# A change to a kernel

A Trainium2 kernel in raw Bass. Each change is traced through the code before it is run; then its result is given, and at the end why.

## The inputs

From the reference program:

~~~python
D_MODEL = 1024
BATCH = 1
SEQ = 1024
DEPTH = 2
DEC_BATCH = 1
DEC_SEQ = 32
PAST_LEN = 256
CHUNK = 64
Q_BLOCK = 128
N_A_LAYERS = DEPTH // 2
N_B_LAYERS = DEPTH - N_A_LAYERS
ALPHA = (2.0 * DEPTH) ** 0.25
BETA = (8.0 * DEPTH) ** -0.25
LN_EPS = 1e-5
RMS_EPS = 1e-6
GDN_HEADS = 8
GDN_DK = 128
GDN_DV = 128
GDN_CONV = 4
GDN_QK = GDN_HEADS * GDN_DK
GDN_V = GDN_HEADS * GDN_DV
GDN_CONV_CH = 2 * GDN_QK + GDN_V
GDN_PROJ = 2 * GDN_QK + 2 * GDN_V + 2 * GDN_HEADS
MLA_HEADS = 8
MLA_NOPE = 128
MLA_ROPE = 64
MLA_V = 128
MLA_KV_LORA = 256
MLA_Q_LORA = 384
ROPE_THETA = 10000.0
MLA_SCALE = (MLA_NOPE + MLA_ROPE) ** -0.5
D_FF = 2816
FFN_CONV = 3
kernel_name = 'hybrid_gdn_mla_streaming_step'
~~~

The reference program's inputs, by name, type and shape:

~~~text
x_prompt: float32 [1, 1024, 1024]
x_sample: float32 [1, 32, 1024]
c_prompt: float32 [1, 1024]
c_sample: float32 [1, 1024]
state_gdn: float32 [1, 1, 8, 128, 128]
state_gdn_conv: float32 [1, 1, 3, 3072]
state_ffn_conv: float32 [1, 2, 2, 5632]
cache_ckv: float32 [1, 256, 256]
cache_kpe: float32 [1, 256, 64]
ada_w: float32 [4, 1024, 3072]
ada_b: float32 [4, 3072]
ln_g: float32 [4, 1024]
ln_b: float32 [4, 1024]
gdn_w_in: float32 [1, 1024, 4112]
gdn_conv_w: float32 [1, 4, 3072]
gdn_a_log: float32 [1, 8]
gdn_dt_bias: float32 [1, 8]
gdn_norm_g: float32 [1, 128]
gdn_w_out: float32 [1, 1024, 1024]
kv_w_down: float32 [1024, 320]
kv_norm_g: float32 [256]
kv_w_up: float32 [256, 2048]
mla_w_dq: float32 [1, 1024, 384]
mla_q_norm_g: float32 [1, 384]
mla_w_uq: float32 [1, 384, 1536]
mla_w_out: float32 [1, 1024, 1024]
ffn_w_in: float32 [2, 1024, 5632]
ffn_b_in: float32 [2, 5632]
ffn_conv_w: float32 [2, 3, 5632]
ffn_conv_b: float32 [2, 5632]
ffn_w_down: float32 [2, 2816, 1024]
~~~

## The kernel

This version passes the check below. Parts that the changes do not touch are left out, as marked.

~~~python
import math
from contextlib import ExitStack
import concourse.bass as bass
from concourse import mybir
D = 1024
KB = D // 128
SEQ, DEC, PAST = 1024, 32, 256
GAP = 4
SAM = SEQ + GAP
T = SAM + DEC
CHS = [(0, 354), (354, 354), (708, 352)]
NCH = len(CHS)
CW = 354
HEADS = 8
GT = SEQ // 128
QKVB = 24
ZB = 8
# ... lines 18 to 27 left out
S_A = 0
S_AB = QKVB + ZB - 2
S_WO = S_A + QKVB + ZB + 1
# ... lines 31 to 40 left out
P_LNG = P_ADAB + NSUB * ADAM
# ... lines 42 to 52 left out
C_ID, C_ONE, C_CUM, C_EPSI, C_NEG, C_SELC, C_ROT, C_MASK = range(8)
# ... lines 54 to 89 left out
def build(nc, xT, cT, cB, ws, wada0, wada, par, cst, s0, cs, msk, pckv, pkpe, y, o_gdn, o_gcv, s_gdn, o_fcv, o_ckv, o_kpe):
# ... lines 91 to 94 left out
    with ctx:
# ... lines 96 to 116 left out
        PAR = sb("PAR", [128, NPAR])
        CST = sb("CST", [128, NCST, 128])
# ... lines 119 to 124 left out
        HH_AT = here[0]
# ... lines 126 to 129 left out
        ident = CST[:, C_ID, :]
# ... lines 131 to 148 left out
        ADS, = phase_memory(HH_AT, [("ADS", [2, D], fp32)])
# ... lines 150 to 205 left out
        QPE, QT, KT0, KT1, PR0, PR1, OH0, QPX, SMX, VT = phase_memory(HH_AT, [
            ("QPE", [128, HEADS // 2, T], fp32), ("QT", [128, T], fp32), ("KT0", [128, KEYS], fp32), ("KT1", [128, KEYS], fp32),
            ("PR0", [128, SEQ], fp32), ("PR1", [128, SEQ], fp32), ("OH0", [128, T], fp32),
            ("QPX", [128, T], fp32), ("SMX", [128, 4, GT + 1], fp32), ("VT", [128, 11, 512], fp32)])
# ... lines 210 to 215 left out
        SQM, RSM = phase_memory(FREE, [("SQM", [128, 2, 3, CW], fp32), ("RSM", [128, 2, CW], fp32)])
        SQK, = phase_memory(FREE, [("SQK", [128, 3, LB, CW], fp32)])
        QLH_AT = LAT_AT + 8 * LB * KPAD + r32(4 * KEYS)
# ... lines 219 to 225 stand in the diff
        raw_ld = [sem(f"raw_ld{n}") for n in range(2)]
        hi_done, lo_done = sem("hi_done"), sem("lo_done")
        ws_begun = sem("ws_begun")
# ... lines 229 to 231 left out
        ada0_row, ada0_sb = sem("ada0_row"), sem("ada0_sb")
        ada_ld = [sem(f"ada_ld{n}") for n in range(6)]
        ada0_ps, cb_ld, cb_rdy, ada_ch, ada_sum = sem("ada0_ps"), sem("cb_ld"), sem("cb_rdy"), sem("ada_ch"), sem("ada_sum")
# ... lines 235 to 242 left out
        up_done, up_ev = sem("up_done"), sem("up_ev")
# ... lines 244 to 257 left out
        ab_ps, gx, bg_rdy, s0_ld, g_ini, rs_ch, uf_rdy = (sem(n) for n in ("ab_ps", "gx", "bg_rdy", "s0_ld", "g_ini", "rs_ch", "uf_rdy"))
# ... lines 259 to 264 left out
        ks_ps, r_rdy, ur_ps, w_rdy, sn_ps, oo_ps, oo_rdy, s_rdy = (sem(n) for n in (
            "ks_ps", "r_rdy", "ur_ps", "w_rdy", "sn_ps", "oo_ps", "oo_rdy", "s_rdy"))
        def need(e, s, count):
            e.wait_ge(s, count + CREDIT.get(s, 0))
            if not isinstance(count, int) and e.engine == mybir.EngineType.Pool:
# ... lines 270 to 278 stand in the diff
            e.tensor_tensor(WL[u][:, :], RAW[:, u, :], WH[u][:, :].bitcast(fp32), ALU.subtract).then_inc(lo_done, 1)
        def three(e, out, w, c, mh, ml, first, last, begins=False):
            mm = e.matmul(out, WH[w][:, c:c + 128], mh, start=first, stop=False)
            if begins:
                mm.then_inc(ws_begun, 1)
            e.matmul(out, WH[w][:, c:c + 128], ml, start=False, stop=False)
            return e.matmul(out, WL[w][:, c:c + 128], mh, start=False, stop=last)
        def dense(e, n, u, g, gu, ready=None, kb=KB, mh=None, ml=None, c=0, begins=True, rows=None):
            need(e, hi_done, n + 1)
            need(e, lo_done, n + 1)
            for ch, (c0, cw) in enumerate(CHS):
                if ready:
                    ready(ch)
                need(e, up_ev, group_at(g - 2, ch))
                for k in range(kb):
                    if rows:
# ... lines 295 to 297 left out
                mm.then_inc(up_done, 1)
# ... lines 299 to 330 left out
        def dense_chunk(e, n, u, g, gu, ch, begins, mh=None, ml=None, rows=None):
# ... lines 332 to 341 left out
            mm.then_inc(up_done, 1)
# ... lines 343 to 363 left out
        def pe_mean(e, q, ch):
# ... lines 365 to 368 left out
            if ch == 2 and q < 3:
                mm.then_inc(ws_begun, 1)
            e.matmul(PS[:, ch, 0:cw], con(C_ONE), X[:, KB - 1, c0:c0 + cw], start=False, stop=True).then_inc(mean_ps, 1)
# ... lines 372 to 403 left out
        def act_rstd(a, q, ch):
            cw = CHS[ch][1]
            a.wait_ge(var_ps, 3 * q + ch + 1)
            a.activation(LN_R[q][ch][:, 0:cw], PS[:, 3 + ch, 0:cw], ACT.Ln, scale=1.0 / D, bias=EPS[:, 0:1]).then_inc(std_rdy, 1)
            a.wait_ge(std_rdy, 6 * q + 2 * ch + 1)
            a.activation(LN_R[q][ch][:, 0:cw], LN_R[q][ch][:, 0:cw], ACT.Exp, scale=-0.5).then_inc(std_rdy, 1)
# ... lines 410 to 420 left out
        def act_affine(a, q, ch):
# ... lines 422 to 424 left out
            for b in range(KB):
# ... lines 426 to 430 left out
                else:
                    ins = a.activation(X[:, b, c0:c0 + cw], X[:, b, c0:c0 + cw], ACT.Identity,
                                       scale=PAR[:, P_LNG + KB * q + b:P_LNG + KB * q + b + 1], bias=bias)
# ... lines 434 to 455 left out
        def pool_sum(p, q, m, ch):
# ... lines 457 to 472 left out
            p.tensor_tensor(out, a if m == 1 else out, b, ALU.add).then_inc(sum_rdy, 1)
# ... lines 474 to 482 left out
        def vec_center(v, q, ch, b):
# ... lines 484 to 487 left out
            v.scalar_tensor_tensor(X[:, b:b + 2, c0:c0 + cw], PS[:, ch, 0:cw].unsqueeze(1).to_broadcast([128, 2, cw]), -1.0 / D,
                                   X[:, b:b + 2, c0:c0 + cw], ALU.mult, ALU.add).then_inc(cen_rdy, 1)
# ... lines 490 to 515 left out
        def vec_tail(v, q, update, groups, cut, first=iter(())):
# ... lines 517 to 542 left out
            split_lo(v, n + 1, (n + 1) % 2)
# ... lines 544 to 548 left out
        def pe_ada(e):
            for j in range(2):
# ... lines 551 to 553 left out
                mm.then_inc(ada0_row, 1)
            e.wait_ge(par_ld, 32)
            for m in range(KB):
                if m % 4 == 0:
# ... lines 558 to 567 stand in the diff
                if j % 2 == 0:
                    v.wait_ge(ada0r_ld[j // 2], 32)
                for st in range(2):
                    if j or st:
                        v.wait_ge(ada0_sum, 2 * j + st)
                    v.tensor_tensor_reduce(out=PS[:, B_ADA:B_ADA + 2, :].rearrange("p b c -> p (b c)"), in0=AD0R[j][:, :], in1=CB[:, st, :],
                                           scale=1.0, scalar=0.0, op0=ALU.mult, op1=ALU.add,
# ... lines 575 to 578 left out
            v.scalar_tensor_tensor(ADA[:, 0, KB:2 * KB, :], ADA[:, 0, KB:2 * KB, :], 1.0, b[:, KB:, :], ALU.add, ALU.add).then_inc(ada_done, 1)
            v.wait_ge(ada0_ps, 1)
            v.tensor_tensor(ADA[:, 0, 0:KB, :], PS[:, B_AB, 0:2 * KB].rearrange("p (m c) -> p m c", c=2), b[:, 0:KB, :], ALU.add).then_inc(ada_done, 1)
# ... lines 582 to 610 left out
        def pe_ada_gate(e, n):
# ... lines 612 to 617 left out
            if n % 2:
                mm.then_inc(ada0_row, 1)
        def pe_ada_columns(e):
            e.wait_ge(uf_rdy, 2)
            for m in range(KB):
                if m % 4 == 0:
                    e.wait_ge(ada0_sb, 2 + m // 4 + 1)
                mm = e.transpose(PS[:, 2, 2 * m:2 * m + 2], ADGS[0:2, 128 * m:128 * m + 128], CST[0:2, C_ID, 0:2])
            mm.then_inc(ada0_ps, 1)
        def act_ada_gate(a):
            for j in range(2):
                a.wait_ge(ada0_row, 2 + j + 1)
                a.activation(ADGS[:, 512 * j:512 * j + 512], PS[0:2, FB_ + j, :], ACT.Copy).then_inc(ada0_sb, 1)
        def vec_ada_gate(v):
            v.wait_ge(ada0_ps, 2)
            b = PAR[:, P_ADAB + 2 * KB:P_ADAB + ADAM].unsqueeze(2).to_broadcast([128, KB, 2])
            v.tensor_tensor(ADA[:, 0, 2 * KB:, :], PS[:, 2, 0:2 * KB].rearrange("p (m c) -> p m c", c=2), b, ALU.add).then_inc(ada_done, 1)
            v.wait_ge(ada_done, ADA_LGB + 3)
            v.tensor_scalar(ADA[:, 0, 2 * KB:, :], ADA[:, 0, 2 * KB:, :], 1.0, None, ALU.add).then_inc(ada_done, 1)
            v.wait_ge(ada_done, ADA_LGB + 4)
        def vec_ada_constants(v, s, e):
            v.tensor_scalar(ADA[:, s:e, KB:2 * KB, :], ADA[:, s:e, KB:2 * KB, :], 1.0, 1.0 / ALPHA, ALU.add, ALU.mult).then_inc(ada_done, 1)
            v.tensor_scalar(ADA[:, s:e, 2 * KB:, :], ADA[:, s:e, 2 * KB:, :], 1.0, None, ALU.add).then_inc(ada_done, 1)
# ... lines 641 to 649 left out
            for mode, q, sub in uses:
                v.tensor_tensor(LGB[:, mode, 1], LGB[:, mode, 1], ADA[:, sub, 0:KB, :], ALU.add).then_inc(ada_done, 1)
        ADA_LGB = 10
        def ada_of(n, z):
            return (3 * n - QKVB, 3) if z else (2 * n, 2)
        def load_ada(e, n, u, z, newest=2):
            m, k = ada_of(n, z)
# ... lines 657 to 665 stand in the diff
                    if st:
                        need(v, ada_ch, m + q + 1)
                    else:
                        need(v, ada_used, m + q)
# ... lines 670 to 675 stand in the diff
        def tb(hs, ch):
            return (TBQ[0], TB, TBQ[1])[ch] if hs == 3 else (TB, TBA, TBB)[ch]
        def act_hin_chunk(a, hs):
            def hin(ch):
                c0, cw = CHS[ch]
                a.wait_ge(tmp_rdy, tmp_count(hs, ch))
                if hs == 3:
                    need(a, up_done, 3 * (G_M + LB) + ch + 1)
                a.activation(HH[:, :, c0:c0 + cw], tb(hs, ch)[:, :, 0:cw], ACT.Copy).then_inc(hh_rdy, 1)
            return hin
        def make_hin(e, s, hs, ch):
            c0, cw = CHS[ch]
            out = tb(hs, ch)
            if s is None:
# ... lines 690 to 719 left out
        def con(m, P=128, M=128):
            return CST[0:P, m, 0:M]
# ... lines 722 to 754 left out
        def pe_tn(e, i, n):
            P = TP[i]
            U = UU[i % 2]
            for g in G2:
                e.wait_ge(u_rdy, uv(i, n, g))
# ... lines 760 to 767 stand in the diff
                    out = PS[0:P, 2 + g, (h % 4) * 128:(h % 4) * 128 + P]
                    if n < TL[i] - 1:
                        mm = e.matmul(out, U[0:P, h, 0:P], PP[0:P, h, 0:P], start=True, stop=True)
# ... lines 771 to 773 left out
        def pe_to_tokens(e, i, src, b, done):
            P = TP[i]
            for g in G2:
                for h in heads(g):
                    mm = e.transpose(PS[0:P, b + g, (h % 4) * 128:(h % 4) * 128 + 128], src[:, h, 0:P], ident)
# ... lines 779 to 795 left out
        def pe_gb(e):
            P = TP[0]
            e.wait_ge(gb_rdy, 1)
            for g in G2:
                for h in heads(g):
                    mm = e.matmul(PS[:, FB_ + g, (h % 4) * 128:(h % 4) * 128 + P], SQ[1][0:P, h, :], con(C_CUM, P, P), start=True, stop=True)
                mm.then_inc(gb_ps, 1)
        def pe_mask(e):
            P = TP[0]
            for g in G2:
                e.wait_ge(eg_rdy, g + 1)
                for h in heads(g):
                    out = PS[0:P, FB_ + g, (h % 4) * 128:(h % 4) * 128 + P]
                    e.matmul(out, SQ[1][0:P, h, 0:P], con(C_CUM, P, P), start=True, stop=False)
# ... lines 810 to 816 stand in the diff
                for h in heads(g):
                    mm = e.matmul(PS[0:P, b + g, (h % 4) * 128:(h % 4) * 128 + P], KF[i % 3][:, h, 0:P], rhs[:, h, 0:P], start=True, stop=True)
                mm.then_inc(done, 1)
# ... lines 820 to 822 left out
        def pe_kq(e, i):
            if i == 0:
                e.wait_ge(gam_rdy, 8)
            elif i == 1:
                e.wait_ge(ada0_sb, 4)
# ... lines 828 to 939 left out
        def act_pp(a, i, n, g):
# ... lines 941 to 943 left out
            a.activation(grp(PP, g, P)[:, :, 0:P], bank(g, P, P), ACT.Copy).then_inc(pp_rdy, 1)
# ... lines 945 to 949 left out
        def act_kd(a, i):
            P = TP[i]
            past(a, sn_ps, 2 * (i - 2))
            for h in range(HEADS):
                ins = a.activation(KD[i % 3][0:P, h, :], PS[0:P, FA + h // 4, (h % 4) * 128:(h % 4) * 128 + 128], ACT.Identity,
                                   scale=EKD[0:P, 8 * i + h:8 * i + h + 1])
                if h % 4 == 3:
# ... lines 957 to 963 stand in the diff
            if i:
                a.wait_ge(gb_ld, 16 * i)
                a.activation(SQ[0][:, :, 0:P], GB[:, :, 0:P], ACT.Exp).then_inc(eg_rdy, 2)
                return
            for g in G2:
                a.wait_ge(gb_ps, g + 1)
                a.activation(grp(SQ[0], g)[:, :, 0:P], bank(FB_ + g, 128, P), ACT.Exp).then_inc(eg_rdy, 1)
# ... lines 971 to 979 left out
        def act_gam(a, i, g):
# ... lines 981 to 987 left out
            for h in heads(g):
                src = GB[0:P, h, 0:P] if i else PS[0:P, FB_ + g, (h % 4) * 128:(h % 4) * 128 + P]
                a.activation(GAM[0:P, h, 0:P], src, ACT.Exp,
                             bias=GCN[0:P, 8 * i + h:8 * i + h + 1]).then_inc(gam_rdy, 1)
        def act_vb(a, i):
# ... lines 993 to 997 left out
            for g in G2:
                a.wait_ge(t1v_ps, 2 * i + g + 1)
                for h in heads(g):
                    ins = a.activation(VB[i % 2][0:P, h, :], PS[0:P, FA + g, (h % 4) * 128:(h % 4) * 128 + 128], ACT.Identity,
                                       scale=NN[0:P, 8 * i + h:8 * i + h + 1])
                ins.then_inc(vb_rdy, 1)
        def act_w(a, i, g):
            P = TP[i]
            a.wait_ge(ur_ps, 2 * i + g + 1)
            for h in heads(g):
                ins = a.activation(VB[i % 2][0:P, h, :], PS[0:P, FB_ + g, (h % 4) * 128:(h % 4) * 128 + 128], ACT.Identity,
                                   scale=RHO[0:P, 8 * i + h:8 * i + h + 1])
            ins.then_inc(w_rdy, 1)
        def act_out(a, i):
# ... lines 1012 to 1018 left out
            a.activation(OB[i % 2][0:P, :, :], two(FA, P), ACT.Copy).then_inc(oo_rdy, 1)
# ... lines 1020 to 1030 left out
        def act_out_upper(a, ch, half):
# ... lines 1032 to 1036 left out
            a.activation(HL[:, b, c0:c0 + cw], OUTT[:, b, c0:c0 + cw], ACT.Copy).then_inc(oh_rdy, 1)
        def act_gdn(a):
# ... lines 1039 to 1086 left out
            act_squares_out(a, LAST - 1)
            act_out_upper(a, 0, 0)
            act_out_upper(a, 0, 1)
            split_hi(a, S_WO, S_WO % 2)
            act_w(a, LAST, 0)
            act_w(a, LAST, 1)
            act_out_upper(a, 1, 0)
            act_out(a, LAST)
            act_squares_out(a, LAST)
            act_out_upper(a, 1, 1)
            a.wait_ge(s_rdy, 2 * GT + 2)
            a.dma_start(o_gdn, SP0[:, :, :]).then_inc(out_done, 16)
            split_hi(a, S_WO + 1, (S_WO + 1) % 2)
            act_out_upper(a, 2, 0)
            act_out_upper(a, 2, 1)
            a.wait_ge(out_done, 48)
        def vec_red(v, i, m):
            P = TP[i]
            v.wait_ge((sqq_rdy, sqk_rdy)[m], i + 1)
            v.tensor_reduce(SSA[0:P, 16 * i + 8 * m:16 * i + 8 * m + 8], SQ[1 - m][0:P, :, :], AX.X, ALU.add).then_inc((ssq_rdy, ssk_rdy)[m], 1)
        def vec_rho(v, i):
# ... lines 1108 to 1111 left out
            v.tensor_scalar(SSE[0:P, :], SSA[0:P, 16 * i + 8:16 * i + 16], RMS_EPS, None, ALU.add).then_inc(rs_ch, 1)
# ... lines 1113 to 1115 left out
            v.tensor_tensor(RHO[0:P, c], RHO[0:P, c], BETAG[0:P, i, 8:16], ALU.mult).then_inc(rho_rdy, 1)
# ... lines 1117 to 1180 left out
        def vec_so(v, i):
# ... lines 1182 to 1184 left out
            v.scalar_tensor_tensor(r, SSA[0:P, 16 * i:16 * i + 8], 128.0 * 128.0 * RMS_EPS, SSO[0:P, 8 * i:8 * i + 8],
                                   ALU.mult, ALU.add).then_inc(sv_rdy, 1)
            v.wait_ge(sv_rdy, 2 * i + 1)
            v.tensor_scalar(r, r, 1.0 / 128, 128.0 * RMS_EPS * RMS_EPS, ALU.mult, ALU.add).then_inc(sv_rdy, 1)
# ... lines 1189 to 1257 left out
        def pool_gb(p):
            P = TP[0]
            p.tensor_copy(SQ[1][0:P, :, :], BETAG[0:P, 0, 0:8].unsqueeze(2).to_broadcast([P, 8, 128])).then_inc(gb_rdy, 1)
        def pool_gm(p, i):
            P = TP[i]
            p.wait_ge(eg_rdy, 2 * i + 2)
            p.tensor_tensor(GB[0:P, :, 0:P], GB[0:P, :, 0:P], con(C_NEG, P, P).unsqueeze(1).to_broadcast([P, 8, P]), ALU.add).then_inc(gb_rdy, 1)
# ... lines 1265 to 1268 left out
        def pool_mask(p, i, n):
# ... lines 1270 to 1278 left out
            p.tensor_tensor(AM[x % 3][0:P, :, 0:P], M1[i % 2][0:P, :, 0:P],
                            con(C_MASK + n, P, P).unsqueeze(1).to_broadcast([P, 8, P]), ALU.mult).then_inc(am_rdy, 1)
# ... lines 1281 to 1291 left out
        def pool_gdn(p):
# ... lines 1293 to 1299 left out
            for i in range(GT + 1):
# ... lines 1301 to 1316 left out
                    pool_qe(p, a)
                if i == 1:
                    p.wait_ge(z_ld, 16)
                    p.memset(OUTT[:, :, SEQ:SAM], 0.0).then_inc(gap_rdy, 1)
            pool_ro(p, LAST - 1)
            split_lo(p, S_WO, S_WO % 2)
            pool_ro(p, LAST)
        def act_split_run(a, n0, n):
            for q in range(n):
                split_hi(a, n0 + q, (n0 + q) % 2)
        def pool_split_run(p, n0, n):
            for q in range(n):
                split_lo(p, n0 + q, (n0 + q) % 2)
        def pe_proj(e, q, n0, g0, ready):
# ... lines 1331 to 1339 left out
            for m in range(2 if q == 0 else 0, KB - 2):
                dense(e, n0 + m, (n0 + m) % 2, g0 + m, (g0 + m) % 2, None, KB, mh, ml, rows=ready if m == 0 else None)
# ... lines 1342 to 1344 left out
        def vec_proj(v, q, s, g0):
            def update(m, ch):
                c0, cw = CHS[ch]
                need(v, up_done, group_at(g0 + m, ch))
                for a, w, st in pieces(c0, cw):
                    ins = v.scalar_tensor_tensor(X[:, m, a:a + w], PS[:, 3 * ((g0 + m) % 2) + ch, a - c0:a - c0 + w],
                                                 ADA[:, s, 2 * KB + m, st:st + 1], X[:, m, a:a + w], ALU.mult, ALU.add)
                ins.then_inc(up_ev, 1)
# ... lines 1353 to 1357 left out
                for ch in range(NCH):
                    update(m, ch)
            vec_tail(v, q, lambda ch, i: update(KB - 2 + i, ch), 2, 1)
        def pool_proj(p, q, n0):
            for m in range(1, KB):
                split_lo(p, n0 + m, (n0 + m) % 2)
                if 1 < m < KB - 1:
                    pool_sum(p, q, m - 1, 2)
            pool_sums(p, q)
        def slab_of(n0, j, f, half):
            at = n0 + 6 * j - 2
# ... lines 1369 to 1417 left out
        def act_ffn(a, l, n0, g0):
            x0, z0 = l * FB, l * (FB + 2)
            def copy_out(j, f, half, chunks=range(NCH)):
# ... lines 1421 to 1427 left out
                for ch in chunks:
# ... lines 1429 to 1431 left out
                    if c0 + cw <= SEQ:
                        a.activation(UF[:, half, GAP + c0:GAP + c0 + cw], src[:, 0:cw], ACT.Identity, bias=bias).then_inc(up_ev, 1)
                    else:
                        a.activation(UF[:, half, GAP + c0:GAP + SEQ], src[:, 0:SEQ - c0], ACT.Identity, bias=bias)
                        a.activation(UF[:, half, GAP + SAM:GAP + T], src[:, SAM - c0:T - c0], ACT.Identity, bias=bias).then_inc(up_ev, 1)
# ... lines 1437 to 1439 left out
            def upper(j, f):
                need(a, ft_rdy, z0 + 2 * j + f + 1)
                need(a, dn_ps, l * 3 * KB * NP + 3 * KB * j)
                a.activation(FH[:, f, :], FT[:, f, :], ACT.Copy).then_inc(fh_rdy, 1)
# ... lines 1444 to 1447 left out
            def last_upper(ch):
                c0, cw = CHS[ch]
                need(a, ft_rdy, z0 + FB + ch)
                a.activation(HH[:, 1, c0:c0 + cw], FT[:, 1, c0:c0 + cw], ACT.Copy).then_inc(fh_rdy, 1)
# ... lines 1452 to 1486 left out
            a.activation(HH[:, 0, :], FT[:, 0, :], ACT.Copy).then_inc(fh_rdy, 1)
# ... lines 1488 to 1540 left out
        def vec_ffn(v, l, s, g0):
# ... lines 1542 to 1558 left out
            def gate(j, f):
# ... lines 1560 to 1565 left out
                v.scalar_tensor_tensor(FT[:, f, :], CF[:, 1, :], PSF[:, f, 11:12], CF[:, 0, :], ALU.add, ALU.mult).then_inc(ft_rdy, 1)
# ... lines 1567 to 1586 left out
            def last_gate(ch):
# ... lines 1588 to 1590 left out
                v.scalar_tensor_tensor(FT[:, 1, c0:c0 + cw], CF[:, 1, c0:c0 + cw], PSF[:, 1, 11:12], CF[:, 0, c0:c0 + cw],
                                       ALU.add, ALU.mult).then_inc(ft_rdy, 1)
# ... lines 1593 to 1642 left out
        def rms_root(a, r, ch, bank_, nb):
# ... lines 1644 to 1647 left out
            a.activation(RSM[:, (3 * r + ch) % 2, 0:cw], PS[:, bank_, 0:cw], ACT.Sqrt, scale=1.0 / (128 * nb), bias=EPS[:, 1:2]).then_inc(mstd_rdy, 1)
# ... lines 1649 to 1686 left out
        def q_upper(a, ch):
            c0, cw = CHS[ch]
            a.wait_ge(mnrm_rdy, 3 + ch + 1)
            a.activation(QLH[:, :, c0:c0 + cw], QLF[:, :, c0:c0 + cw], ACT.Copy).then_inc(lh_rdy, 1)
# ... lines 1691 to 1694 left out
        def pe_rope(e, z, ch, buf, g):
# ... lines 1696 to 1701 left out
            e.matmul(PS[:, 6 + (3 * z + ch) % 2, 0:cw], con(C_ROT), buf[:, c0:c0 + cw], start=True, stop=True).then_inc(rot_ps, 1)
        def vec_rope(v, z, ch, buf, tmp):
# ... lines 1704 to 1715 left out
            v.tensor_tensor(buf[:, c0:c0 + cw], buf[:, c0:c0 + cw], tmp[:, c0:c0 + cw], ALU.add).then_inc(rope_rdy, 1)
# ... lines 1717 to 1720 left out
        def act_evac_chunk(a, g, out, ch):
            c0, cw = CHS[ch]
            need(a, up_done, group_at(g, ch))
            a.activation(out[:, c0:c0 + cw], PS[:, 3 * (g % 2) + ch, 0:cw], ACT.Copy).then_inc(up_ev, 1)
# ... lines 1725 to 1770 left out
        def pe_v(e, B, b):
# ... lines 1772 to 1778 left out
            for k in range(LB):
                c = slice(512 * k, 512 * k + 512)
                mm = e.matmul(out, CKH[:, k, c0:c0 + 128], WH[w][:, c], start=(k == 0), stop=False)
                if b == 0 and k == 0:
                    mm.then_inc(ws_begun, 1)
# ... lines 1784 to 1867 left out
        def act_q(a, h, ch):
# ... lines 1869 to 1871 left out
            a.activation(QT[:, c0:c0 + cw], PS[:, P_BANK["q", h, ch], 0:cw], ACT.Copy).then_inc(qv_ev, 1)
        def act_v(a, B, b):
            a.wait_ge(pj_ps, P_DONE["v", B, b])
            past(a, ov_ps, NQ * HALF * B)
            a.activation(VT[:, b, :], PS[:, P_BANK["v", B, b], :], ACT.Copy).then_inc(qv_ev, 1)
# ... lines 1877 to 1895 left out
        def act_ov(a, x):
# ... lines 1897 to 1901 left out
            a.activation(OH[h % 2][:, q0:q0 + P], PS[:, 6, 0:P], ACT.Copy).then_inc(ov_ev, 1)
# ... lines 1903 to 2046 left out
        def act_rest(a):
# ... lines 2048 to 2101 left out
            a.activation(CKH[:, :, :], CKF[:, :, :], ACT.Copy).then_inc(lh_rdy, 1)
# ... lines 2103 to 2116 left out
            for ch, (c0, cw) in enumerate(CHS):
                for buf, b0, h0, n in O_PARTS:
                    a.activation(HH[:, h0:h0 + n, c0:c0 + cw], buf[:, b0:b0 + n, c0:c0 + cw], ACT.Copy).then_inc(hh_rdy, 1)
# ... lines 2120 to 2181 left out
        def final_outputs(sp):
            for ch, (c0, cw) in enumerate(CHS):
                sp.wait_ge(x_rdy, 9 + ch + 1)
                sp.dma_start(y[:, :, c0:c0 + cw], X[:, :, c0:c0 + cw]).then_inc(y_st, 16)
            sp.wait_ge(y_st, 16 * NCH)
            sp.wait_ge(out_done, 112)
        block = ctx.enter_context(nc.Block())
        @block.sync
        def _(sp):
            def load(n, u, wait=True):
                if wait:
                    need(sp, hi_done, n - 1)
                    need(sp, lo_done, n - 1)
                sp.dma_start(RAW[:, u, :], ws[ds(n, 1), :, :].rearrange("a p n -> p (a n)")).then_inc(raw_ld[u], 16)
            def load_rows(j0, j1):
                for j in range(j0, j1):
                    sp.dma_start(AD0R[j][:, :], wada[(NSUB - 1) * ADAM + j, :, :]).then_inc(ada0r_ld[j // 2], 16)
            def load_x(ch):
                c0, cw = CHS[ch]
                sp.dma_start(X[:, :, c0:c0 + cw], xT[:, :, c0:c0 + cw]).then_inc(cols_ld[ch], 16)
            sp.dma_start(CT[:, :, :], cT).then_inc(c_ld, 16)
            sp.dma_start(CB[:, :, :], cB).then_inc(cb_ld, 16)
            load_rows(0, 2)
# ... lines 2205 to 2216 stand in the diff
            for s_, k in CREDIT.items():
                sp.sem_inc(s_, k)
            with sp.Fori(1, S_WO // 2) as i:
                for u in range(2):
                    load(2 * i + u, u)
            load(S_WO - 1, 0)
            need(sp, ada_sum, QKVB + ZB)
            for u in range(2):
                need(sp, v_st[u], 16 * QKVB // 2)
            load_kq(sp, 0)
# ... lines 2227 to 2233 stand in the diff
                sp.dma_start(ADG[j][:, :, :], wada0[:, 2 + j, :, :]).then_inc(ada0_ld[j], 16)
            sp.wait_ge(gt_st, 16)
            for i in range(1, GT + 1):
                if i > 1:
                    sp.wait_ge(gam_rdy, 8 * i)
                sp.dma_start(GB[:, :, :], gsc[8 * i:8 * i + 8, :].rearrange("h t -> (h t)").partition_broadcast(128)).then_inc(gb_ld, 16)
                if i == 1:
                    for u in range(2):
                        need(sp, v_st[u], 16 * (QKVB + ZB) // 2)
                    sp.wait_ge(ada0_row, 4)
                    sp.dma_start(OUTT[:, :, :], scr[QKVB:QKVB + ZB, :, :].rearrange("b p t -> p b t")).then_inc(z_ld, 16)
            sp.wait_ge(sn_ps, 2 * LAST)
            load(S_WO, 1)
            with sp.Fori(S_WO // 2 + 1, NSLAB // 2) as i:
                for u in range(2):
                    load(2 * i + u, u)
            if NSLAB % 2:
                load(NSLAB - 1, 0)
            final_outputs(sp)
        @block.scalar
        def _(act):
            act.wait_ge(c_ld, 16)
# ... lines 2256 to 2265 stand in the diff
                c0, cw = CHS[ch]
                if c0 + cw <= SEQ:
                    act.activation(UB[u][:, GAP + c0:GAP + c0 + cw], PS[:, 3 * u + ch, 0:cw], ACT.Copy).then_inc(up_ev, 1)
                else:
                    act.activation(UB[u][:, GAP + c0:GAP + SEQ], PS[:, 3 * u + ch, 0:SEQ - c0], ACT.Copy)
                    act.activation(UB[u][:, GAP + SAM:GAP + T], PS[:, 3 * u + ch, SAM - c0:T - c0], ACT.Copy).then_inc(up_ev, 1)
            def first_tap(n, u, evacuated):
                need(act, pst_rdy, n + 1)
                need(act, up_ev, evacuated)
                act.activation(CV[u][:, :], UB[u][:, GAP - (GC - 1):GAP - (GC - 1) + T], ACT.Copy, scale=PST[:, u, 0:1]).then_inc(tap_rdy, 1)
# ... lines 2276 to 2295 left out
            def body(i, z, last=False):
                for u in range(2):
                    n = 2 * i + u
                    load_ada(act, n, u, z)
                    for ch, (c0, cw) in enumerate(CHS):
                        need(act, up_done, 3 * n + ch + 1)
                        if z:
                            if ch == 0:
                                need(act, v_st[u], 16 * i)
                            act.activation(VV[u][:, c0:c0 + cw], PS[:, 3 * u + ch, 0:cw], ACT.Silu).then_inc(up_ev, 1)
# ... lines 2306 to 2323 left out
            with act.Fori(QKVB // 2, S_AB // 2) as i:
                body(i, True)
            def gate(n, u, b):
                need(act, v_st[u], 16 * (b // 2))
                for ch, (c0, cw) in enumerate(CHS):
                    need(act, up_done, 3 * n + ch + 1)
                    act.activation(VV[u][:, c0:c0 + cw], PS[:, 3 * u + ch, 0:cw], ACT.Silu).then_inc(up_ev, 1)
                need(act, up_ev, 3 * n + 3)
                act.dma_start(scr[b, :, :], VV[u][:, :]).then_inc(v_st[u], 16)
            load_ada(act, S_AB, 0, True)
            for ch, (c0, cw) in enumerate(CHS):
                need(act, up_done, 3 * S_AB + ch + 1)
                act.activation(AB[:, c0:c0 + cw], PS[:, ch, 0:cw], ACT.Copy).then_inc(up_ev, 1)
                if ch == 0:
# ... lines 2338 to 2360 stand in the diff
        def _(pool):
            for u in range(2):
# ... lines 2363 to 2367 left out
            split_lo(pool, 0, 0)
            split_lo(pool, 1, 1)
# ... lines 2370 to 2380 left out
            split_lo(pool, 2, 0)
            for u in range(2):
                tail(u, u, 5 + u)
            split_lo(pool, 3, 1)
            with pool.Fori(1, QKVB // 2) as i:
                for u in range(2):
# ... lines 2387 to 2389 left out
                    split_lo(pool, n + 2, u)
            pool.wait_ge(cst_ld, 16)
            def scale_x(b):
# ... lines 2393 to 2410 stand in the diff
        def _(v):
            vec_ada(v)
# ... lines 2413 to 2418 left out
            with v.Fori(0, QKVB // 2) as i:
                for u in range(2):
# ... lines 2421 to 2423 left out
                    for j in range(1, GC):
                        if j > 1:
                            v.wait_ge(vec_ch, n * (GC - 2) + j - 1)
                        v.scalar_tensor_tensor(CV[u][:, :], src(j), PST[:, u, j:j + 1], CV[u][:, :], ALU.mult, ALU.add)\
                            .then_inc(vec_ch if j < GC - 1 else conv_done, 1)
                    vec_ada_sums(v, n, u, i, False)
            with v.Fori(QKVB // 2, S_AB // 2) as i:
# ... lines 2431 to 2456 stand in the diff
            v.wait_ge(x_scaled, 2 + KB)
            need(v, ada_sum, QKVB + ZB)
# ... lines 2459 to 2463 left out
        def _(pe):
# ... lines 2465 to 2469 left out
            def rows(ch, p):
                pe.wait_ge(hh_rdy, 4 * ch + p + 1)
                pe.wait_ge(hl_rdy, 4 * ch + p + 1)
            for ch in range(NCH):
                for u in range(2):
                    dense_chunk(pe, u, u, u, u, ch, (ch, u) in ((0, 0), (2, 1)), rows=rows if u == 0 else None)
            pe.wait_ge(cst_ld, 16)
            body(1, False)
            with pe.Fori(2, QKVB // 2) as i:
                body(i, False)
            with pe.Fori(QKVB // 2, S_AB // 2) as i:
                body(i, True)
            dense(pe, S_AB, 0, S_AB, 0)
            def to_tokens(ch):
                if ch == 1:
                    need(pe, up_ev, 3 * (S_AB + 1))
                    need(pe, ab_pad, 1)
                    for t in range(GT + 1):
# ... lines 2488 to 2508 stand in the diff
_INS = ["xT", "cT", "cB", "ws", "wada0", "wada", "par", "cst", "s0", "cs", "msk", "pckv", "pkpe"]
_OUTS = [("y", (128, KB, T)), ("o_gdn", (128, HEADS, 128)), ("o_gcv", (128, QKVB, 2, GC - 1)), ("s_gdn", (128, HEADS, 128)),
# ... lines 2511 to 2603 left out
~~~

## The check

Each version is built for the chip and then run in the instruction-level simulator with its race detector on. The run must end, and the outputs must be finite and agree with the reference within bounds. A version can fail by a data race, a semaphore race, a deadlock, NaN or inf, wrong values, a read of memory that it has not written, or a refusal by the build. The simulator fills memory that was never written with NaN and refuses most reads of bytes that still belong to an earlier tile.

## Change 1, to the kernel above

~~~diff
--- before.py
+++ after.py
@@ -219,7 +219,7 @@
         TBQ = phase_memory(QLH_AT, [("TBQ0", [128, KB, CW], fp32), ("TBQ1", [128, KB, CW], fp32)])
         ROPT, = phase_memory(LAT_AT, [("ROPT", [128, T], fp32)])
         PS = ctx.enter_context(nc.psum_tensor("PS", [128, 8, 512], fp32))
-        B_ADA, B_AB = 6, 5
+        B_ADA, B_AB, B_DEC = 6, 5, 3
         scr = nc.dram_tensor("scr", (QKVB + ZB, 128, T), fp32, kind="Internal").ap()
         gsc = nc.dram_tensor("gsc", ((GT + 1) * HEADS, 128), fp32, kind="Internal").ap()
         cols_ld, par_ld, cst_ld, c_ld = [sem(f"cols_ld{n}") for n in range(NCH)], sem("par_ld"), sem("cst_ld"), sem("c_ld")
@@ -270,9 +270,12 @@
                 e.sem_inc(pool_step, 1)
         CREDIT = {ada_used: 4, up_ev: 6, conv_done: 2, tail_rdy: 2, v_st[0]: 16, v_st[1]: 16, v_done: 2, dn_ev: 2,
                   o_st[0]: 16, o_st[1]: 16}
-        def split_hi(e, n, u):
+        def split_hi(e, n, u, unused=None):
             need(e, raw_ld[u], (n - u) * 8 + 16)
-            need(e, ws_begun, n)
+            if unused is None:
+                need(e, ws_begun, n)
+            elif unused:
+                need(e, up_done, unused)
             e.activation(WH[u][:, :], RAW[:, u, :], ACT.Copy).then_inc(hi_done, 1)
         def split_lo(e, n, u):
             need(e, hi_done, n + 1)
@@ -558,10 +561,9 @@
                     e.wait_ge(ada0_sb, m // 4 + 1)
                 mm = e.transpose(PS[:, B_AB, 2 * m:2 * m + 2], ADS[0:2, 128 * m:128 * m + 128], CST[0:2, C_ID, 0:2])
             mm.then_inc(ada0_ps, 1)
-        def act_ada(a):
-            for j in range(2):
-                a.wait_ge(ada0_row, j + 1)
-                a.activation(ADS[:, 512 * j:512 * j + 512], PS[0:2, j, :], ACT.Copy).then_inc(ada0_sb, 1)
+        def act_ada(a, j):
+            a.wait_ge(ada0_row, j + 1)
+            a.activation(ADS[:, 512 * j:512 * j + 512], PS[0:2, j, :], ACT.Copy).then_inc(ada0_sb, 1)
         def vec_ada(v):
             v.wait_ge(cb_rdy, 1)
             for j in range(KB):
@@ -657,9 +659,9 @@
             for q in range(k):
                 need(e, ada_used, m - newest if z else 2 * (n - 2) + q + 1)
                 e.dma_start(ADR[:, 3 * u + q, :], wada[ds(m + q, 1), :, :].rearrange("a p n -> p (a n)")).then_inc(ada_ld[3 * u + q], 16)
-        def vec_ada_sums(v, n, u, i, z):
+        def vec_ada_sums(v, n, u, i, z, rows=None):
             m, k = ada_of(n, z)
-            for q in range(k):
+            for q in rows or range(k):
                 need(v, ada_ld[3 * u + q], 16 * (i - QKVB // 2) + 16 if q == 2 else 16 * i + 16)
                 need(v, cb_rdy, 1)
                 for st in range(2):
@@ -670,6 +672,8 @@
                     ins = v.tensor_tensor_reduce(out=PS[:, B_ADA:B_ADA + 2, :].rearrange("p b c -> p (b c)"), in0=ADR[:, 3 * u + q, :], in1=CB[:, st, :],
                                                  scale=1.0, scalar=0.0, op0=ALU.mult, op1=ALU.add, accum_out=ACC[:, u, q, st:st + 1])
                     ins.then_inc(ada_used if st else ada_ch, 1)
+            if rows and k - 1 not in rows:
+                return
             need(v, ada_used, m + k)
             v.tensor_tensor(ADA[:, :, :, :].rearrange("p s m c -> p (s m) c")[:, ds(m + ADAM, k), :], ACC[:, u, 0:k, :],
                             PAR[:, ds(m + P_ADAB + ADAM, k)].unsqueeze(2).to_broadcast([128, k, 2]), ALU.add).then_inc(ada_sum, 1)
@@ -760,8 +764,6 @@
                 e.wait_ge(pp_rdy, lv(i, n, g))
                 if n == 0:
                     past(e, uf_rdy, 2 * (i - 1) + g + 1)
-                    if i == 0:
-                        e.wait_ge(gx, 9)
                     if i == 1:
                         e.wait_ge(ada_done, ADA_LGB + 3)
                 for h in heads(g):
@@ -810,7 +812,7 @@
                     mm = e.matmul(out, con(C_ID, P, P), con(C_NEG, P, P), start=False, stop=True)
                 mm.then_inc(gb_ps, 1)
         def pe_gt(e):
-            e.transpose(PS[0:8 * (GT + 1), 3, 0:128], GCN[:, :], ident).then_inc(ab_ps, 1)
+            e.transpose(PS[0:8 * (GT + 1), B_AB, 0:128], GCN[:, :], ident).then_inc(ab_ps, 1)
         def pe_gram(e, i, b, rhs, done):
             P = TP[i]
             for g in G2:
@@ -957,7 +959,7 @@
                     ins.then_inc(kd_rdy, 1)
         def act_gt(a):
             a.wait_ge(ab_ps, 3)
-            a.activation(GTR[0:8 * (GT + 1), :], PS[0:8 * (GT + 1), 3, 0:128], ACT.Copy, scale=-1.0).then_inc(gx, 1)
+            a.activation(GTR[0:8 * (GT + 1), :], PS[0:8 * (GT + 1), B_AB, 0:128], ACT.Copy, scale=-1.0).then_inc(gx, 1)
         def act_eg(a, i):
             P = TP[i]
             a.wait_ge(ssk_rdy, i + 1)
@@ -2205,12 +2207,12 @@
             sp.dma_start(AD0[0][:, :, :], wada0[:, 0, :, :]).then_inc(ada0_ld[0], 16)
             load_rows(2, 6)
             sp.dma_start(AD0[1][:, :, :], wada0[:, 1, :, :]).then_inc(ada0_ld[1], 16)
+            load(0, 0, False)
+            load(1, 1, False)
             load_rows(6, 8)
             sp.dma_start(PAR[:, :], par).then_inc(par_ld, 16)
             sp.dma_start(CST[:, C_ID, :], cst[:, C_ID, :]).then_inc(par_ld, 16)
-            load(0, 0, False)
             load_x(0)
-            load(1, 1, False)
             load_x(1)
             load_x(2)
             sp.dma_start(CST[:, C_ID + 1:, :], cst[:, C_ID + 1:, :]).then_inc(cst_ld, 16)
@@ -2227,7 +2229,7 @@
             load_v(sp, 0)
             load_kq(sp, 1)
             load_kq(sp, 2)
-            sp.wait_ge(gx, 9)
+            sp.wait_ge(gx, 10)
             sp.dma_start(gsc, GTR[0:8 * (GT + 1), :]).then_inc(gt_st, 16)
             need(sp, up_done, 3 * (QKVB + ZB) + 3)
             for j in range(2):
@@ -2256,10 +2258,11 @@
             act.activation(SC[:, :, :], CT[:, :, :], ACT.Silu).then_inc(sc_done, 1)
             act.wait_ge(cb_ld, 16)
             act.activation(CB[:, :, :], CB[:, :, :], ACT.Silu).then_inc(cb_rdy, 1)
-            act_ada(act)
+            act_ada(act, 0)
             split_hi(act, 0, 0)
+            split_hi(act, 1, 1, 0)
+            act_ada(act, 1)
             act_first(act, 0)
-            split_hi(act, 1, 1)
             act_first(act, 1)
             act_first(act, 2)
             def copies(u, ch):
@@ -2338,23 +2341,23 @@
                     load_ada(act, S_AB + 1, 1, True, 3)
             split_hi(act, S_AB + 2, 0)
             need(act, ab_ps, 1)
-            need(act, bg_rdy, 1)
+            act.activation(GX[:, 0], PS[:, B_AB, 0:(GT + 1) * 16].rearrange("p (t c) -> p t c", c=16)[:, :, 8:16], ACT.Copy).then_inc(gx, 1)
             act.activation(BETAG[:, :, 8:16], PS[:, B_AB, 0:(GT + 1) * 16].rearrange("p (t c) -> p t c", c=16)[:, :, 0:8], ACT.Sigmoid).then_inc(gx, 1)
             act.activation(AL[:, :], PAR[:, P_ALOG:P_ALOG + 8], ACT.Exp).then_inc(gx, 1)
             need(act, bg_rdy, 4)
             act.activation(GX[:, 2], GX[:, 1], ACT.Exp).then_inc(gx, 1)
-            need(act, gx, 3)
+            need(act, gx, 4)
             act.activation(GX[:, 2], GX[:, 2], ACT.Ln, bias=1.0).then_inc(gx, 1)
             gate(S_AB + 1, 1, S_AB)
             act.wait_ge(out_done, 16)
             act.wait_ge(bg_rdy, 9)
-            act.activation(EGN[:, :], PS[:, B_ADA, 0:8 * (GT + 1)], ACT.Exp).then_inc(gx, 1)
-            act.activation(EGL[:, :], PS[:, B_ADA + 1, 0:8 * (GT + 1)], ACT.Exp).then_inc(gx, 1)
+            act.activation(EGN[:, :], PS[:, B_DEC, 0:8 * (GT + 1)], ACT.Exp).then_inc(gx, 1)
+            act.activation(EGL[:, :], PS[:, B_DEC + 1, 0:8 * (GT + 1)], ACT.Exp).then_inc(gx, 1)
             act.activation(EKD[:, 8:], EKD[:, 8:], ACT.Exp).then_inc(gx, 1)
             act.activation(EKD[0:DEC, 0:8], EKD[0:DEC, 0:8], ACT.Exp).then_inc(gx, 1)
             act_gt(act)
             gate(S_AB + 2, 0, S_AB + 1)
-            act.wait_ge(gx, 9)
+            act.wait_ge(gx, 10)
             act_gdn(act)
             act_rest(act)
         @block.gpsimd
@@ -2393,18 +2396,17 @@
                 pool.tensor_scalar(X[:, b, :], X[:, b, :], ALPHA, None, ALU.mult).then_inc(x_scaled, 1)
             need(pool, conv_done, QKVB)
             pool.memset(AB[:, T:], 0.0).then_inc(ab_pad, 1)
-            with pool.Fori(QKVB // 2, (QKVB + ZB) // 2 - 1) as i:
-                for u in range(2):
-                    split_lo(pool, 2 * i + u + 2, u)
-            split_lo(pool, QKVB + ZB, 0)
-            for b in range(KB):
-                scale_x(b)
+            for n in range(QKVB + 2, QKVB + ZB + 1):
+                split_lo(pool, n, n % 2)
+                scale_x(n - QKVB - 2)
+            scale_x(KB - 1)
             pool.memset(EXPO[:, 0:8], -1.0)
             pool.memset(EXPO[:, 8:16], 0.5)
             pool.memset(EXPO[:, 16:24], -0.5)
             pool.memset(SP0[:, :, :], 0.0).then_inc(g_ini, 1)
             pool.wait_ge(g_ini, 1)
             need(pool, bg_rdy, 6)
+            need(pool, ada_sum, QKVB + ZB)
             pool_gdn(pool)
             pool_rest(pool)
         @block.vector
@@ -2431,26 +2433,27 @@
                 for u in range(2):
                     vec_ada_sums(v, 2 * i + u, u, i, True)
             vec_ada_sums(v, S_AB, 0, S_AB // 2, True)
-            need(v, ab_ps, 1)
+            need(v, gx, 1)
             shp = [128, GT + 1, 8]
-            v.tensor_tensor(GX[:, 0], PS[:, B_AB, 0:(GT + 1) * 16].rearrange("p (t c) -> p t c", c=16)[:, :, 8:16],
+            v.tensor_tensor(GX[:, 0], GX[:, 0],
                             PAR[:, P_DTB:P_DTB + 8].unsqueeze(1).to_broadcast(shp), ALU.add).then_inc(bg_rdy, 1)
             need(v, bg_rdy, 1)
             v.tensor_scalar(GX[:, 1], GX[:, 0], 0.0, None, ALU.min).then_inc(bg_rdy, 1)
             v.tensor_scalar(GX[:, 3], GX[:, 0], 0.0, None, ALU.max).then_inc(bg_rdy, 1)
             need(v, bg_rdy, 3)
             v.tensor_tensor(GX[:, 1], GX[:, 1], GX[:, 3], ALU.subtract).then_inc(bg_rdy, 1)
-            vec_ada_sums(v, S_AB + 1, 1, S_AB // 2, True)
-            need(v, gx, 4)
+            vec_ada_sums(v, S_AB + 1, 1, S_AB // 2, True, (0,))
+            need(v, gx, 5)
             v.tensor_tensor(GX[:, 0], GX[:, 3], GX[:, 2], ALU.add).then_inc(bg_rdy, 1)
             need(v, bg_rdy, 5)
             v.scalar_tensor_tensor(BETAG[:, :, 0:8], GX[:, 0], -1.0, AL[:, :].unsqueeze(1).to_broadcast(shp), ALU.mult, ALU.mult).then_inc(bg_rdy, 1)
+            vec_ada_sums(v, S_AB + 1, 1, S_AB // 2, True, (1, 2))
             v.wait_ge(ab_ps, 2)
-            v.tensor_scalar(GCN[:, :], PS[:, B_ADA, 0:8 * (GT + 1)], -1.0, None, ALU.mult).then_inc(bg_rdy, 1)
+            v.tensor_scalar(GCN[:, :], PS[:, B_DEC, 0:8 * (GT + 1)], -1.0, None, ALU.mult).then_inc(bg_rdy, 1)
             v.wait_ge(bg_rdy, 7)
-            v.tensor_tensor(EKD[:, 8:], GCN[:, 8:], PS[:, B_ADA + 1, 8:8 * (GT + 1)], ALU.add).then_inc(bg_rdy, 1)
-            v.tensor_tensor(EKD[0:DEC, 0:8], GCN[0:DEC, 0:8], PS[0:DEC, B_ADA + 1, 0:8], ALU.add).then_inc(bg_rdy, 1)
-            v.wait_ge(gx, 6)
+            v.tensor_tensor(EKD[:, 8:], GCN[:, 8:], PS[:, B_DEC + 1, 8:8 * (GT + 1)], ALU.add).then_inc(bg_rdy, 1)
+            v.tensor_tensor(EKD[0:DEC, 0:8], GCN[0:DEC, 0:8], PS[0:DEC, B_DEC + 1, 0:8], ALU.add).then_inc(bg_rdy, 1)
+            v.wait_ge(gx, 7)
             v.tensor_scalar(EGN[:, :], EGN[:, :], -1.0, None, ALU.mult).then_inc(bg_rdy, 1)
             v.wait_ge(bg_rdy, 10)
             v.wait_ge(g_ini, 1)
@@ -2488,21 +2491,22 @@
                         mm = pe.transpose(PS[:, B_AB, t * 16:t * 16 + 16], AB[0:16, tile_start(t):tile_start(t) + 128], CST[0:16, C_ID, 0:16])
                     mm.then_inc(ab_ps, 1)
                 if ch == 2:
-                    need(pe, gx, 1)
+                    need(pe, gx, 2)
             dense(pe, S_AB + 1, 1, S_AB + 1, 1, to_tokens)
             def decays(ch):
                 if ch == 1:
                     need(pe, bg_rdy, 6)
-                    pe.matmul(PS[:, B_ADA, 0:8 * (GT + 1)], con(C_CUM), BETAG[:, :, 0:8], start=True, stop=True)
-                    pe.matmul(PS[:, B_ADA + 1, 8:8 * (GT + 1)], con(C_ONE), BETAG[:, 1:, 0:8], start=True, stop=True)
-                    pe.matmul(PS[:, B_ADA + 1, 0:8], con(C_ONE, DEC), BETAG[0:DEC, 0, 0:8], start=True, stop=True).then_inc(ab_ps, 1)
+                    need(pe, up_ev, 3 * (S_AB + 1) + 2)
+                    pe.matmul(PS[:, B_DEC, 0:8 * (GT + 1)], con(C_CUM), BETAG[:, :, 0:8], start=True, stop=True)
+                    pe.matmul(PS[:, B_DEC + 1, 8:8 * (GT + 1)], con(C_ONE), BETAG[:, 1:, 0:8], start=True, stop=True)
+                    pe.matmul(PS[:, B_DEC + 1, 0:8], con(C_ONE, DEC), BETAG[0:DEC, 0, 0:8], start=True, stop=True).then_inc(ab_ps, 1)
                 if ch == 2:
                     pe.wait_ge(bg_rdy, 9)
-                    need(pe, up_ev, 3 * (S_AB + 1) + 1)
+                    need(pe, up_ev, 3 * (S_AB + 2))
                     pe_gt(pe)
             dense(pe, S_AB + 2, 0, S_AB + 2, 0, decays)
             need(pe, up_ev, 3 * (S_AB + 2))
-            pe.wait_ge(gx, 8)
+            pe.wait_ge(gx, 10)
             pe.wait_ge(g_ini, 1)
             pe_gdn(pe)
             pe_rest(pe)
~~~

### Trace

1. Hunks in order.
 - `B_DEC = 3` is named: PSUM banks 3 and 4 for the decays.
 - `split_hi` gets `unused`, which replaces the `ws_begun` wait or drops it.
 - `act_ada` takes one `j`: ADS halves, PSUM banks 0 and 1.
 - `vec_ada_sums` gets `rows` and an early return: ACC, `ada_ch`, `ada_used`, `ada_sum`.
 - `pe_tn` loses `e.wait_ge(gx, 9)`.
 - `pe_gt` and `act_gt` move from bank 3 to B_AB (5).
 - The sync queue loads RAW slabs 0 and 1 earlier; `gsc` waits `gx` 10.
 - ACT: slab 1 is split before `act_ada(act, 1)`; a new copy PSUM→GX[:, 0] increments `gx`; the decays are read from B_DEC.
 - Pool: the loop is unrolled with `scale_x` interleaved; new wait on `ada_sum`.
 - Vector: GX[:, 0] is added in place; slab S_AB+1's sums are split into (0,) and (1, 2).
 - PE: `gx` 2, B_DEC, new `up_ev` waits, `gx` 10.

2. Constants: QKVB=24, ZB=8, S_AB=30, S_WO=33. Slab n uses WH[n%2] and banks 3*(n%2)+ch. Slab 30 uses 0,1,2; slab 31 uses 3,4,5; slab 32 uses 0,1,2. B_AB=5 is slab 31's ch 2 bank; B_DEC 3 and 4 are its ch 0 and 1 banks. Banks 6 and 7 hold the `tensor_tensor_reduce` dump.

3. `split_hi(act, 1, 1, 0)`: `unused` is 0, not None, and falsy, so there is no wait except `raw_ld[1]` at (1-1)*8+16=16. WH[1] has had no reader before slab 1. Could WH[1]'s bytes alias something used early, such as AD0 or AD0R? The layout lines are left out. The old wait `ws_begun` ≥ 1 meant slab 0's matmul had begun, and so stood behind the whole ada prologue on PE. The value 0 deliberately says that nothing has used WH[1]. The RAW load for slab 1 was already unwaited (`load(1, 1, False)`), so RAW is free from the start; WH cannot be settled from print.

4. ADS between the halves: `act_ada(a, 0)` waits `ada0_row` 1, `act_ada(a, 1)` waits 2. Their order on ACT and their `ada0_sb` values are as before. Does PE need slab 1's split before `ada0_row` 2? `pe_ada` waits only on ada loads and `sc_done`, so no cycle. The sync queue issues loads 0 and 1 without waits, so `raw_ld[1]` arrives whatever the order. `split_lo(pool, 1, 1)` needs `hi_done` 2, which now comes earlier.
   Does the `ws_begun` count still rise properly? PE increments it at (0,0) and (2,1) through `dense_chunk`, untouched.

5. `gx` count. New order on ACT: copy 1, Sigmoid 2, AL 3, Exp 4, Ln 5, EGN 6, EGL 7, EKD 8, EKD small 9, `act_gt` 10.
   - `need(act, gx, 4)` before Ln covers the Exp. Matches.
   - Vector `need(v, gx, 1)` covers the copy, and `need(v, gx, 5)` covers Ln and AL.
   - `v.wait_ge(gx, 7)` before negating EGN: EGN is 6, so it is covered.
   - PE `gx, 2`: both B_AB reads finished before ch 2 of slab 31 writes bank 5.
   - `sp` and ACT wait 10. All increments come from one in-order engine, so each threshold is met by one set only.
   Was the removed `need(act, bg_rdy, 1)` guarding anything? It kept ACT off bank 5 while Vector read it. Vector no longer reads B_AB, so the guard has nothing left to protect.

6. GX[:, 0] copy: the source view is [128, GT+1, 8] and GX[:, 0] has that shape by the later operand of the same `shp`. The PSUM read is fp32 on ACT, which is legal. `to_tokens` signals `ab_ps` 1 after the transposes and ACT waits on it. Vector's in-place add at `bg_rdy` 1 follows `gx` 1. The next writer of GX[:, 0] is Vector's `GX[:, 3] + GX[:, 2]` at 5, whose readers at 2 and 3 are waited by `bg_rdy` 3. ACT's Exp reads GX[:, 1] after `bg_rdy` 4. Ordered.

7. Vector rows split. Slab 31: `ada_of` gives m=3*31-24=69, k=3. First call `rows=(0,)`: q=0, `k - 1 not in rows` is 2 not in (0,), so it returns. Second call (1, 2): 2 is in rows, so it goes on to `ada_used` ≥ m+3=72 and sums ACC[:, 1, 0:3]. `ada_ch` and `ada_used` rise once per q in sequence, so m+q holds. With st=0 it waits `ada_used` m+q, which q=1 meets from q=0.
   Is ACT able to supply the ADR rows? `load_ada` for slab 31 was issued before `split_hi(act, S_AB + 2, 0)`, ahead of these waits. In the gap Vector waits `gx` 5, which needs `bg_rdy` 4, already issued. No cycle.

8. `ab_ps` order on PE: transposes 1, decays 2, gt 3. Decays: ch 1 of slab 32 waits `bg_rdy` 6 and `up_ev` 3*31+2=95. Slab 31 evacuates 3*31+1..3 = 94, 95, 96, so 95 means banks 3 and 4 are read. ACT's `gate(S_AB + 1, ...)` follows Ln and depends on `up_done` for slab 31, done earlier. Is `up_ev` counted by other engines here? In this section ACT alone raises it. CREDIT 6 is added by `need`.
   Do the decays writing banks 3 and 4 meet another engine there? ACT's ch 2 read is bank 5. Clean.

9. The decay groups: bank 4 takes columns 8 on with `start=True`, then columns 0–7 with `start=True`. Per the Trainium skill's PSUM page, the second clears bits and not data, and neither accumulates further, so the values stand.
   Reader collisions: Vector reads bank 3 for GCN (`bg_rdy` 7), then bank 4 (8, 9). ACT reads banks 3 and 4 after `bg_rdy` 9. The two do not overlap.

10. `pe_gt` at ch 2 waits `bg_rdy` 9 and `up_ev` 96, so ACT has read bank 5 ch 2. Then the transpose writes bank 5, and `act_gt` reads it at `ab_ps` 3. Deadlock question: ACT runs gate(31), waits `out_done` 16, `bg_rdy` 9, four Exps, then `act_gt` wants `ab_ps` 3. PE's `pe_gt` needs only `bg_rdy` 9 and gate(31). Before it, slab 32's ch waits are `up_ev` group_at(30, ch), met by the AB evacuation. GCN is ready at 7. No cycle. Vector's `gx` 7 comes from the Exps, before `act_gt`.

11. Does the removed `gx, 9` in `pe_tn` lose an order? PE itself now waits `gx` 10 before `pe_gdn`, which is stronger; `gx` 10 requires `ab_ps` 3, issued before. Bank 5 is reused by GDN only afterwards. Banks 3 and 4 are free too, since `gx` 7 and `bg_rdy` 9 precede it.

12. Banks 6 and 7: before, PE's decays were written there after Vector's sums. Now the last Vector writes there are slab 31's rows. Who next uses them? `pe_gb` and the GDN banks FB_. PE reaches `pe_gdn` after `gx` 10, which needs `bg_rdy` 9, issued by Vector after the (1, 2) sums; the sums themselves wait `ada_used` 72 before `ada_sum`. Ordered.
   Slab 32 has no ada rows: 3*32-24=72, and `need(sp, ada_sum, 32)` counts slabs 0..31.

13. Pool: the old loop, i=12..14, u=0..1, split 26..31, then 32. The new one has n in range(26, 33): 26..32, with `scale_x(0..6)`, then 7. u=n%2 matches. Does `scale_x` hold a wait that stalls `split_lo`? Its one printed line, a `tensor_scalar`, holds no wait. X is read by `act_first` and `vec_first` for slab inputs, finished by `conv_done` 24, which Pool already waited. The `cst_ld` wait precedes it too. The new `need(pool, ada_sum, 32)`: `need` on Pool adds a step only for a non-int count, and 32 is an int. Vector reaches `ada_sum` 32 without needing Pool's `pool_gdn`; its sums precede `v.wait_ge(g_ini, 1)`. Pool's memset of SP0 comes before. `x_scaled` totals are unchanged, 2+KB.

14. Early RAW loads: sync has no wait between, so they only move in the queue. `par_ld` 32 counts two 16s as before.

15. Weighing. The riskiest change is the unguarded write of WH[1] ahead of the prologue's end; the printed lines show no earlier user, and RAW[1] was already loaded unguarded. The second is the move of the decays into banks 3 and 4, closed by `need(pe, up_ev, 3 * (S_AB + 1) + 2)`. Every renumbered `gx` threshold agrees with its producer. The forecast is a pass, with the unseen memory layout under WH[1] as the remaining doubt.

Verdict before the run: it passes the check (chance of passing: 77 in 100).

### Result

The version passed the check. It also gave the right result on a Trainium2 chip.

## Why change 1 passed

A near version failed with a data race:

~~~text
RaceCondition: Single-core race (core 0)
READ(KD2_132) without proper synchronization with prior op WRITE(WH0_51) which is Activation instruction #875, but this READ is only synchronized with Activation instructions through #874.
Prior Instruction I-1767 : ACT Activation wait:S[up_done]>=99 out=[dt.float32r@WH0_51_set:[[1024, 128], [1, 1024]]] in=[dt.float32@RAW_50_set:[[2048, 128], [1, 1024]], 0, 1, 0] func=ActivationFunctionType.Copy  update:S[hi_done]++1
[cut]
~~~

From that version to this one:

~~~diff
--- before.py
+++ after.py
@@ -1093,5 +1093,4 @@
             act_w(a, LAST, 0)
             act_w(a, LAST, 1)
-            split_hi(a, S_WO + 1, (S_WO + 1) % 2, 3 * S_WO)
             act_out_upper(a, 1, 0)
             act_out(a, LAST)
@@ -1100,4 +1099,5 @@
             a.wait_ge(s_rdy, 2 * GT + 2)
             a.dma_start(o_gdn, SP0[:, :, :]).then_inc(out_done, 16)
+            split_hi(a, S_WO + 1, (S_WO + 1) % 2)
             act_out_upper(a, 2, 0)
             act_out_upper(a, 2, 1)
@@ -1323,5 +1323,4 @@
             pool_ro(p, LAST - 1)
             split_lo(p, S_WO, S_WO % 2)
-            split_lo(p, S_WO + 1, (S_WO + 1) % 2)
             pool_ro(p, LAST)
         def act_split_run(a, n0, n):
@@ -1364,6 +1363,5 @@
         def pool_proj(p, q, n0):
             for m in range(1, KB):
-                if (q, m) != (0, 1):
-                    split_lo(p, n0 + m, (n0 + m) % 2)
+                split_lo(p, n0 + m, (n0 + m) % 2)
                 if 1 < m < KB - 1:
                     pool_sum(p, q, m - 1, 2)
~~~

It holds because slab 1 is the only call printed that drops the `ws_begun` wait. `split_hi(act, 1, 1, 0)` makes the first write of WH[1] by a slab. Every other printed call leaves `unused` at None and keeps `need(e, ws_begun, n)`.

The near version used the `elif unused` branch: `split_hi(a, S_WO + 1, (S_WO + 1) % 2, 3 * S_WO)`, which is slab 34, WH[0], waiting `up_done` 99. That is the message's `wait:S[up_done]>=99`. Slab 32 already brings `up_done` to 3*32+3 = 99, before the GDN part, so the wait held nothing back there.

The message shows that WH0 shares bytes with KD2. KD[2] serves the last chunk, 8 % 3 = 2. The split stood right after `act_w(a, LAST, 1)`, likely #874, whose `w_rdy` is likely all that the blamed read (likely the last state matmul on PE) had from ACT. So #875 could overwrite KD2 first.

Here the call stands after `a.wait_ge(s_rdy, 2 * GT + 2)`, 18, and asks for `ws_begun` 34, likely raised by slab 33, after the GDN matmuls.

Deciding rule, from the message and code: a split must wait for the last reader of every tile on its bytes. The bank moves are closed separately, by `need(pe, up_ev, 3 * (S_AB + 1) + 2)` for banks 3 and 4 and by `need(pe, up_ev, 3 * (S_AB + 2))` for bank 5.

The trace in hindsight. The forecast was right. Steps 8 and 10 decided the bank moves: `up_ev` 95 frees banks 3 and 4, and 96 frees bank 5. Step 5's `gx` counts 1 to 10 recount correctly.

Step 4 is false where it says "`pe_ada` waits only on ada loads and `sc_done`": the printed code also has `e.wait_ge(par_ld, 32)` and a wait on `ada0_sb`. Both follow the `ada0_row` increments, so its finding of no cycle stands.

Step 3 left the bytes under WH[1] open, on layout lines not printed; the simulator pass and the right chip result settle that doubt for this order. It did not check that the remaining calls keep `ws_begun`, the risk that the near version shows. Steps 4, 10 and 12 also leaned on left-out lines (`pe_ada`, `out_done`, `FB_`).

To carry over. When a weight split swaps its buffer-free wait for another count, check that the new count cannot already be met while a tile sharing those bytes still has a reader, not only that the previous slab's matmuls are done.
